# A change to a kernel

A Trainium2 kernel in raw Bass. Each change is traced through the code before it is run; then its result is given, and at the end why.

## The inputs

From the reference program:

~~~python
D_MODEL = 2048
BATCH = 1
SEQ = 256
DEPTH = 2
DEC_BATCH = 8
DEC_SEQ = 1
PAST_LEN = 2048
PAGE_SIZE = 128
RW_HD = 64
RW_W = D_MODEL // 4
RW_HEADS = RW_W // RW_HD
RW_LORA_W = 64
RW_LORA_A = 64
RW_LORA_V = 32
RW_LORA_G = 128
RW_P = 3 * RW_W + RW_LORA_W + RW_LORA_A + RW_LORA_G
RW_GN_EPS = 64e-5
RET_V = 128
RET_QK = 64
RET_W = 3 * D_MODEL // 8
RET_HEADS = RET_W // RET_V
RET_P = 2 * RET_HEADS * RET_QK + 2 * RET_W
ML_V = 128
ML_QK = 64
ML_W = D_MODEL - RW_W - RET_W
ML_HEADS = ML_W // ML_V
ML_P = 2 * ML_HEADS * ML_QK + 2 * ML_W + 2 * ML_HEADS
ML_GATE_CAP = 15.0
MIX_W = RW_W + RET_W + ML_W
P_TOTAL = RW_P + RET_P + ML_P
D_FF = ((8 * D_MODEL + 3 * 256 - 1) // (3 * 256)) * 256
CHUNK = 128
ROPE_BASE = 10000.0
LN_EPS = 1e-5
NORM_EPS = 1e-6
ALPHA = (2 * DEPTH) ** 0.25
BETA = (8 * DEPTH) ** -0.25
kernel_name = 'hymba_rwkv7_retnet_mlstm_step'
~~~

The reference program's inputs, by name, type and shape:

~~~text
x_prompt: float32 [1, 256, 2048]
x_sample: float32 [8, 1, 2048]
state_rw_shift: float32 [2, 8, 2048]
state_rw_wkv: float32 [2, 8, 8, 64, 64]
state_ret: float32 [2, 8, 6, 64, 128]
state_ml_c: float32 [2, 8, 6, 64, 128]
state_ml_n: float32 [2, 8, 6, 64]
state_ml_m: float32 [2, 8, 6]
ln0_g: float32 [2048]
ln0_b: float32 [2048]
w_in: float32 [2, 2048, 6412]
rw_mu: float32 [2, 1792]
rw_w0: float32 [2, 512]
rw_w2: float32 [2, 64, 512]
rw_a0: float32 [2, 512]
rw_a2: float32 [2, 64, 512]
rw_g2: float32 [2, 128, 512]
rw_kk: float32 [2, 512]
rw_ka: float32 [2, 512]
rw_rk: float32 [2, 512]
rw_lnx_g: float32 [2, 512]
rw_lnx_b: float32 [2, 512]
rw_v0: float32 [1, 512]
rw_v1: float32 [1, 2048, 32]
rw_vmu: float32 [1, 32]
rw_v2: float32 [1, 32, 512]
ml_ib: float32 [2, 6]
ml_fb: float32 [2, 6]
ml_norm: float32 [2, 768]
w_out: float32 [2, 2048, 2048]
ln1_g: float32 [2, 2048]
ln1_b: float32 [2, 2048]
w_gate: float32 [2, 2048, 5632]
w_up: float32 [2, 2048, 5632]
w_down: float32 [2, 5632, 2048]
ln2_g: float32 [2, 2048]
ln2_b: float32 [2, 2048]
~~~

## The kernel

This version passes the check below. Parts that the changes do not touch are left out, as marked.

~~~python
import numpy as np
import concourse.bass as bass
from concourse import mybir
F32 = mybir.dt.float32
F32R = mybir.dt.float32r
ALU = mybir.AluOpType
ACT = mybir.ActivationFunctionType
AX = mybir.AxisListType
D = 2048
SEQ, NS = 256, 8
T = SEQ + NS
TW = T + NS
TX = TW + 2
XW = -(-TX // 16) * 16
DEPTH = 2
KB = D // 128
# ... lines 17 to 31 left out
GC = 512
RING = 4
# ... lines 34 to 41 left out
TAIL = 12
IN_ORDER = (3, 4, 5, 6, 7, 0, 1, 2, TAIL, 8, 9, 10, 11)
IN_GROUPS = len(IN_ORDER)
OPEN, RET_FILL = 2, 5
# ... lines 46 to 51 left out
def constants():
    f = np.float32
    p, q = np.arange(128)[:, None], np.arange(128)[None, :]
    ident = (p == q)
# ... lines 56 to 94 left out
def build(nc, a, o):
    mm, tr = nc.tensor.matmul, nc.tensor.transpose
# ... lines 97 to 106 left out
    raw = put("w_raw", [128, RING, 2, GC])
    wh = put("w_hi", [128, RING, 2, GC], F32R)
    wl = put("w_lo", [128, RING, 2, GC], F32R)
# ... lines 110 to 126 left out
    ident, halves, ones = (base[:, i, :] for i in range(3))
    arena = -(-here[0] // 64) * 64
    def at(name, off, shape, dt=F32):
        assert arena + off + int(np.prod(shape[1:])) * 4 <= nc.sbuf_usable_end, name
        return nc.alloc_sbuf_tensor_at(name, shape, dt, offset=arena + off)
    BLK, BLW = T * 4, TW * 4
# ... lines 133 to 154 left out
    F_R = 2 * FB * HW * 4
    F_SG = F_R + KB * BLK
    F_GU = F_SG + 4 * BLK
# ... lines 158 to 160 left out
    R = at("resid", F_R, [128, KB, T])
    sg = at("sig_gate", F_SG, [128, 4, T])
# ... lines 163 to 171 left out
    P_LN = small[0]
    assert F_END + 1024 <= P_LN
    ln_s = little("ln_sum", [128, T])
    ln_m = little("ln_stat", [128, T])
    parts = at("row_parts", P_LN + T * 4, [128, T], F32R)
    prm_rows = [at("params_rows_first", F_SG, [PRM_ROWS, 128]), at("params_rows_next", F_R, [PRM_ROWS, 128])]
    prm0_tok = at("params0_rows", F_SG + 512, [32, 128])
# ... lines 179 to 211 left out
    shift_toks = [at("shift_rows_first", P_RET, [NS, D]), at("shift_rows_next", F_R + 512, [NS, D])]
    shift_out = at("shift_out", O_H + 2 * BLK, [1 + NS, D])
# ... lines 214 to 251 left out
    mdc = at("m_cdecay", B0 + 27296, [128, AP_])
    over_x = lambda name, off, shape: nc.alloc_sbuf_tensor_at(name, shape, F32, offset=x_at + off)
    X_L = KB * XW * 4
    gains = over_x("y_gains", 0, [128, 2, D])
    gains_s = at("y_gains_sample", F_END, [128, 2, 128])
    Y = over_x("y_tokens", X_L, [128, 2, D])
    ysm = over_x("y_sample_rows", X_L + 8 * D, [128, 128])
    ysq_s = over_x("y_sample_squares", X_L + 8 * D + 512, [128, 128])
# ... lines 260 to 269 stand in the diff
    xsq = at("x_sample_squares", 8 * D + 512, [128, 128])
    xcol = at("x_columns", 8 * D + 1024, [128, 64])
    st6 = xcol[:, 0:48].rearrange("p (t k) -> p t k", t=2)
    mv = xcol[:, 48:52].rearrange("p (t k) -> p t k", t=2)
    sd = xcol[:, 52:54]
    xm1, xnm, xm2, xsd = (xcol[:, 54 + i:55 + i] for i in range(4))
    sel_raw = at("selectors_loaded", P_RW, [128, AH + 4, 128])
    ps = nc.alloc_psum_tensor("psum", [128, 8, 512], F32)
    made = {}
    class Names:
        def __getattr__(self, name):
            if name not in made:
                made[name] = nc.alloc_semaphore(name)
            return made[name]
    S = Names()
    raw_loaded = [nc.alloc_semaphore(f"raw_loaded{i}") for i in range(RING)]
    tail_loaded = [nc.alloc_semaphore(f"tail_loaded{i}") for i in range(RING)]
    class Own:
        def __init__(self, eng, sem):
            self.eng, self.sem, self.n = eng, sem, 0
        def mark(self, ins):
            self.n += 1
            ins.then_inc(self.sem, 1)
            return self.n
        def __call__(self, ins):
            self.n += 1
            ins.then_inc(self.sem, 1)
# ... lines 297 to 301 left out
    def quarter(n, q):
        return R1[q][:, :, :] if n % 2 else R[:, 4 * q:4 * q + 4, :]
# ... lines 304 to 344 left out
    def finished(l, pos, n):
        before = l * sum(width(p) - 1 for p in range(OPEN, IN_GROUPS + 4)) + sum(width(p) - 1 for p in range(OPEN, pos))
        return before + n + 1
# ... lines 348 to 380 left out
    class Parts:
        def __init__(self, plan_, one, pos, slabs=GROUP_SLABS):
            self.i, self.one, self.goals, before = 0, one, {}, 0
            at_ = lambda tile: slab_of(pos, slabs, tile)
            for name, n in plan_.items():
                self.goals[name] = max(at_(before), at_(n) - 2, at_(max(n - 1, 0)) // slabs * slabs)
                before = n
# ... lines 388 to 402 left out
    with block:
        @block.sync
        def _(sp):
# ... lines 406 to 409 left out
            def load(s, j, src, k0, c0):
                free(s)
                sp.dma_start(raw[:, j % RING, :, :], src[:, k0:k0 + 2, ds(c0, GC)]).then_inc(raw_loaded[j % RING], 16)
# ... lines 413 to 415 left out
            for l in range(DEPTH):
# ... lines 417 to 424 left out
                for i in range(8 * IN_GROUPS):
                    s, group, k = slab0(l, 'in') + i, IN_ORDER[i // 8], 2 * (i % 8)
                    if group == TAIL:
                        free(s)
                        rj, c0 = raw[:, s % RING], TAIL * GC
                        sp.dma_start(rj[:, :, 0:262], win[:, k:k + 2, c0:c0 + 262]).then_inc(raw_loaded[s % RING], 16)
                        sp.dma_start(rj[:, :, 288:294], win[:, k:k + 2, c0 + 262:c0 + 268]).then_inc(tail_loaded[s % RING], 16)
                        if l:
                            sp.dma_start(rj[:, :, 320:352], v1[:, k:k + 2, :]).then_inc(tail_loaded[s % RING], 16)
                    else:
                        load(s, s, win, k, GC * group)
# ... lines 436 to 479 left out
                for part in ((2, 3, 4, 0, 1), (5, 6, 7)):
                    for g in range(4):
                        for j in part:
                            load(s, s, wo, 2 * j, g * GC)
# ... lines 484 to 516 left out
                with sp.Fori(1, FF_GROUPS) as it:
                    for j in range(16):
                        load(it * 16 + (slab0(l, 'up') + j), j, wg if j < 8 else wu, 2 * (j % 8), it * GC)
                wd = a['w_down'][l].rearrange("(k p) n -> p k n", p=128)
                if l + 1 < DEPTH:
                    with sp.Fori(0, 2) as it:
                        for j in range(2 * DOWN_SLABS):
                            load(it * (2 * DOWN_SLABS) + (slab0(l, 'down') + j), j, wd, 2 * (j % DOWN_SLABS),
                                 it * (2 * GC) + GC * (j // DOWN_SLABS))
                else:
                    for j in range(4 * DOWN_SLABS):
                        load(slab0(l, 'down') + j, j, wd, 2 * (j % DOWN_SLABS), GC * (j // DOWN_SLABS))
                        if j == 28:
                            sp.wait_ge(S.x_taken, 3)
                            sp.dma_start(mod8[:, :], a['c_mod8']).then_inc(S.start_loaded, 16)
# ... lines 532 to 544 stand in the diff
            sp.wait_ge(S.state_stored, 16 * 5 * DEPTH)
            sp.wait_ge(S.ml_stored, 16 * 10 * DEPTH)
        @block.tensor
        def _(pe):
            def product(s, j, g, k0, last_k, bh, bl, nt, blocks=4, ready=None, setat=None, plain=None):
                pe.wait_ge(S.lo_ready, s + 1)
                if plain is not None:
# ... lines 552 to 630 left out
            def to_rows(src, n, w, bank0, sem):
                for b in range(n):
                    last = tr(ps[0:w, bank0 + b // 4, 128 * (b % 4):128 * (b % 4) + 128], src(b), ident)
                last.then_inc(sem, 1)
            def turn_layer(l, bank, c0):
                pe.wait_ge(S.prm_loaded, 16 * (13 * (l + 1) + l))
                pr = PRM_ROWS if l else PRM_ROWS - 4
                tr(ps[:, bank, c0:c0 + pr], prm_rows[l][0:pr, :], ident[0:pr, 0:pr])
                pe.wait_ge(S.shift_loaded, 16 * (l + 1))
                for b in range(KB):
                    last = tr(ps[:, bank + 1, c0 + 8 * b:c0 + 8 * b + 8], shift_toks[l][:, 128 * b:128 * b + 128],
                              ident[0:NS, 0:NS])
                last.then_inc(S.layer_turned, 1)
            def early(n, s, g, nt):
                for j in range(16):
# ... lines 646 to 648 left out
                    if j == 1:
                        pe.wait_ge(S.ln_sum, n + 1)
                        mm(ps[:, 4, 0:T], ones, ln_s[:, :], start=True, stop=True).then_inc(S.ln_sum_all, 1)
                    if j == 6:
                        pe.wait_ge(S.ln_folded, n + 1)
# ... lines 654 to 656 left out
            def turn_rows(blk, bank0, n):
                for b in range(n):
                    bank = ps[:, bank0 + b // 2, 256 * (b % 2):256 * (b % 2) + 256]
                    for t in range(2):
                        last = tr(bank[:, 128 * t:128 * t + 128], x_tok[:, t, 128 * (blk + b):128 * (blk + b) + 128], ident)
# ... lines 662 to 664 left out
            tr(ps[:, 0, 0:32], prm0_tok[:, :], ident[0:32, 0:32]).then_inc(S.prm0_turned, 1)
            pe.wait_ge(S.ln_sum, 1)
            mm(ps[:, 1, 0:1], mod8[:, :], xm1, start=True, stop=True).then_inc(S.ln_sum_all, 1)
            pe.wait_ge(S.ln_folded, 1)
            mm(ps[:, 1, 1:2], mod8[:, :], xm2, start=True, stop=True).then_inc(S.ln_sumsq_all, 1)
            pe.wait_ge(S.ln_scaled, 1)
            turn_rows(0, 4, 2)
            turn_rows(2, 5, 2)
            pe.wait_ge(S.ln_scaled, 2)
            tr(ps[:, 1, 128:256], xs[:, :], ident).then_inc(S.x_turned, 1)
            turn_layer(0, 2, 0)
            pe.wait_ge(S.ln_scaled, 3)
            turn_rows(4, 6, 4)
            def attention(l, ml, n, bg):
# ... lines 679 to 682 left out
                for c in range(NCH):
# ... lines 684 to 691 left out
                    for p in range(AP_):
                        tr(ps[:, 4, 128 * p:128 * p + 128], kw[:, p, CH * c:CH * c + CH], ident)
                    for h in range(AH):
                        last = tr(ps[:, 5 + h // 4, 128 * (h % 4):128 * (h % 4) + 128],
                                  vT(h)[:, CH * c:CH * c + CH], ident)
# ... lines 697 to 737 left out
                for i in range(2 * AP_):
                    last = tr(ps[0:AH * NS, 4 + i // AP_, 128 * (i % AP_):128 * (i % AP_) + 128],
                              kvs[:, i].bitcast(F32).rearrange("p t c -> p (t c)"), ident)
# ... lines 741 to 789 left out
            for l in range(DEPTH):
# ... lines 791 to 794 left out
                else:
                    for j in range(8 * OPEN):
                        if j in (2, 4):
                            pe.wait_ge(S.ln_scaled, 3 + j // 2)
# ... lines 799 to 997 left out
                for c in range(NCH):
                    tr(ps[:, 7, 8 * c:8 * c + AH], row(0)[:, CH * c:CH * c + CH], ident[0:AH, 0:AH])
# ... lines 1000 to 1013 left out
                tr(ps[0:AP_ * NS + AP_, 7, 0:128], mnf[:, :], ident).then_inc(S.state_turned, 1)
# ... lines 1015 to 1042 left out
            def turn(blk, bank0, n=4):
                for b in range(n):
                    for t in range(2):
                        last = tr(ps[:, bank0 + t, 128 * b:128 * b + 128], R[:, blk + b, 128 * t:128 * t + 128], ident)
                return last
            for j in range(YB):
# ... lines 1049 to 1051 left out
                if j in (30, 50, 74):
                    pe.wait_ge(S.evacuated, g0 + g)
                    last = turn(4 * (g - 1), 4 * ((g - 1) % 2))
                    if g == 3:
                        for i, name in enumerate(('ln2_g', 'ln2_b')):
                            last = tr(ps[:, 2, 128 * i:128 * i + 128], gcol[:, i, :], ident)
                    last.then_inc(S.y_turned, 1)
                if j in (2 * DOWN_SLABS, 3 * DOWN_SLABS):
                    pe.wait_ge(S.y_rows, g - 1)
                product(s + j, j, g0 + g, 2 * (j % DOWN_SLABS), FB - 1, hh, hl, T, setat=4 * (g % 2))
            pe.wait_ge(S.y_rows, 3)
            for n in range(4):
# ... lines 1064 to 1073 left out
                        last = mm(out, w0, hh[:, k, 0:T], start=False, stop=(k == FB - 1))
                last.then_inc(S.slab_used, 1)
                if n:
                    pe.wait_ge(S.ln_scaled, 10 * DEPTH + n)
                    if n == 3:
                        pe.wait_ge(S.y_rows, 4)
                    turn(11 + n, 2 * ((n - 1) % 2), 1).then_inc(S.y_turned, 1)
# ... lines 1081 to 1093 stand in the diff
            A = nc.scalar.activation
            def hi4(s0):
                for j in range(RING):
                    act.wait_ge(raw_loaded[j], s0 * 4 + 16)
                    if not (isinstance(s0, int) and s0 < RING):
                        act.wait_ge(S.slab_used, s0 + (j - RING + 1))
                    A(wh[:, j, :, :], raw[:, j, :, :], ACT.Copy).then_inc(S.hi_ready, 1)
# ... lines 1101 to 1103 left out
            def hi1(s, turn=None):
# ... lines 1105 to 1108 left out
                A(wh[:, s % RING, :, :], raw[:, s % RING, :, :], ACT.Copy).then_inc(S.hi_ready, 1)
# ... lines 1110 to 1114 left out
            def behind(l, pos, plan_):
                def one(i):
                    at_, group = pos + i // 8, IN_ORDER[pos + i // 8]
                    for n in range(width(at_) if i % 8 == 7 else 0):
# ... lines 1119 to 1122 left out
                        if group < 3:
                            A(px[:, 4 * group + n, :], ps[:, n, 0:TW], ACT.Copy).then_inc(S.bank_free, 1)
                        elif group < 8:
                            A(pret[:, 4 * group - 14 + n, :], ps[:, n, 0:T], ACT.Copy).then_inc(S.bank_free, 1)
                        elif group == TAIL:
                            A(ptail[:, n, :], ps[:, n, 0:TW], ACT.Copy).then_inc(S.bank_free, 1)
                        else:
                            if group == 8 and n == 0:
                                act.wait_ge(S.a_done, 3 * l + 1)
                            A(pml[:, 4 * (group - 8) + n, :], ps[:, n, 0:T], ACT.Copy).then_inc(S.bank_free, 1)
# ... lines 1133 to 1135 left out
            act.dma_start(x_tok[:, 0:2, 0:D // 2], xp[:, :, 0:D // 2]).then_inc(S.x_loaded, 16)
            act.dma_start(x_tok[:, 0:2, D // 2:D], xp[:, :, D // 2:D]).then_inc(S.start_loaded, 16)
# ... lines 1138 to 1145 left out
            def early(n, s, gam_, bet_, ffn=None):
                def squares(q):
                    act.wait_ge(S.ln_centered, 4 * n + q + 1)
                    A(SQ[:, 4 * q:4 * q + 4, :], quarter(n, q), ACT.Square).then_inc(S.ln_squared, 1)
                def normal(i):
                    b0, b1 = PIECES[i]
                    act.wait_ge(S.slab_used, s + 8 + b1 // 2)
                    act.wait_ge(S.ln_scaled, 5 * n + i + 1)
                    Rp = piece(n, i)
                    for b in range(b1 - b0):
                        ins = A(Rp[:, b, :], Rp[:, b, :], ACT.Identity, scale=gam_(b0 + b), bias=bet_(b0 + b))
                    own(ins)
                    A(xh[:, b0:b1, 0:T], Rp, ACT.Copy).then_inc(S.x_hi_ready, 1)
# ... lines 1159 to 1168 left out
                A(ln_m[:, :], ps[:, 5, 0:T], ACT.Sqrt, bias=eps[:, 0:1], scale=1.0 / D).then_inc(S.ln_std, 1)
# ... lines 1170 to 1188 left out
            def attention(l, ml, n, bg):
                for c in range(NCH):
                    bg.to(f'turn{c}')
                    act.wait_ge(S.a_turned, 2 * n + c + 1)
                    A(ktok[:, c, :], ps[:, 4, 0:384], ACT.Copy)
                    A(vtok[:, c, 0:512], ps[:, 5, :], ACT.Copy)
                    A(vtok[:, c, 512:768], ps[:, 6, 0:256], ACT.Copy).then_inc(S.a_tok, 1)
# ... lines 1196 to 1210 left out
                A(kst[:, :, :].rearrange("p a k -> p (a k)"), ps[:, 4, 0:128 * AP_], ACT.Copy).then_inc(S.a_kv_ready, 1)
# ... lines 1212 to 1242 left out
                if ml:
                    act.wait_ge(S.a_normed, n + 1)
                    A(oh[:, 10:14, :], ay[:, 0:4, :], ACT.Copy).then_inc(S.a_out_hi, 1)
                    bg.step()
                    act.wait_ge(S.a_out, n + 1)
                    A(oh[:, 14:16, :], ay[:, 4:6, :], ACT.Copy).then_inc(S.a_out_hi, 1)
                    bg.to('spread1')
                else:
# ... lines 1251 to 1253 left out
                    A(oh[:, 4:10, :], ay[:, :, :], ACT.Copy).then_inc(S.a_out_hi, 1)
# ... lines 1255 to 1265 left out
            def first_high(j):
                act.wait_ge(raw_loaded[j], 16)
                A(wh[:, j, :, :], raw[:, j, :, :], ACT.Copy).then_inc(S.hi_ready, 1)
            def rows_in(blk, bank0, n, turned):
                act.wait_ge(S.x_turned, turned)
                for b in range(n):
                    c = 256 * (b % 2)
                    last = A(R[:, blk + b, 0:SEQ], ps[:, bank0 + b // 2, c:c + 256], ACT.Identity,
                             scale=prm0[:, blk + b:blk + b + 1], bias=prm0[:, 16 + blk + b:17 + blk + b])
                own(last)
            def high_in(i):
                b0, b1 = PIECES[i]
                A(xh[:, b0:b1, 0:T], piece(0, i), ACT.Copy).then_inc(S.x_hi_ready, 1)
            act.wait_ge(S.ln_sum_all, 1)
            own(A(xnm, ps[:, 1, 0:1], ACT.Copy, scale=-1.0 / D))
            A(xsq[:, :], xs[:, :], ACT.Square, bias=xnm).then_inc(S.ln_squared, 1)
            act.wait_ge(S.ln_sumsq_all, 1)
            A(xsd, ps[:, 1, 1:2], ACT.Sqrt, bias=eps[:, 0:1], scale=1.0 / D).then_inc(S.ln_squared, 1)
            act.wait_ge(S.ln_centered, 1)
# ... lines 1285 to 1304 left out
            for l in range(DEPTH):
# ... lines 1306 to 1314 left out
                A(shift_out[:, :].rearrange("p (a b) -> p a b", a=4), ps[0:1 + NS, 4:8, :], ACT.Copy).then_inc(S.state_rows, 1)
# ... lines 1316 to 1330 left out
                A(gate[:, :, :], ps[:, 4:8, 0:T], ACT.Copy).then_inc(S.rw_g_taken, 1)
# ... lines 1332 to 1356 left out
                for c in range(NCH):
# ... lines 1358 to 1360 left out
                    A(tok[:, :, :], ps[:, 4:7, :], ACT.Copy).then_inc(S.rw_tok, 1)
                    for name in ('pairs', 'more', 'l'):
                        bg.to(f'{name}{c}')
                    if n == 0:
                        act.wait_ge(S.rw_v_mixed, 1)
                        A(vfirst[:, :, :], px[:, 8:12, 0:T], ACT.Copy).then_inc(S.rw_v_first, 1)
                    act.wait_ge(S.rw_l, n + 1)
                    for g, r in enumerate((upper, lower)):
                        last = A(pairs(lm[r, :, :]), halves_of(4, CH, RW_HEADS)[r, :, :, 64 * g:64 * g + 64], ACT.Copy)
                    last.then_inc(S.rw_l_kept, 1)
                    A(pairs(lmx[lower, :, :]), halves_of(4, CH, RW_HEADS)[lower, :, :, 0:64], ACT.Copy).then_inc(S.rw_l_kept, 1)
                    for lev in range(6):
                        bg.to(f'x{c}.{lev}')
                        for q in range(2):
# ... lines 1375 to 1378 left out
                            last = A(xm[r, hs, 0:w], ps[r, 4 + q, 0:4 * w].rearrange("p (h i) -> p h i", i=w), ACT.Copy)
                            if lev:
                                last = A(tm[r, hs, :], ps[r, 6 + q, 0:256].rearrange("p (h i) -> p h i", i=64), ACT.Copy)
# ... lines 1382 to 1385 left out
                    A(pairs(wsb[:, :].rearrange("p (h v) -> p h v", v=64)), halves_of(6, 64, RW_HEADS), ACT.Copy).then_inc(S.rw_w_kept, 1)
                    bg.to(f'u{c}')
                    act.wait_ge(S.rw_u, n + 1)
                    A(usb[:, :], ps[:, 4, :], ACT.Copy, scale=-1.0).then_inc(S.rw_u_kept, 1)
# ... lines 1390 to 1411 left out
                A(oh[:, 0:4, :], yt[:, :, :], ACT.Copy).then_inc(S.rw_out_hi, 1)
                def out_one(i):
                    q = i // 5
                    for n in range(4 if i % 5 == 4 else 0):
# ... lines 1416 to 1419 left out
                        A(R1[q][:, n, :], ps[:, n, 0:T], ACT.Copy).then_inc(S.bank_free, 1)
# ... lines 1421 to 1433 left out
                A(nrow[:, :], ps[0:AP_ * NS + AP_, 7, 0:128], ACT.Copy).then_inc(S.state_rows, 1)
# ... lines 1435 to 1455 left out
                else:
                    s = slab0(l, 'down')
                    for g, (j, m) in enumerate(((4, 28), (32, 20), (52, 24), (76, 12))):
                        his(s + j, m)
                        if g == 3:
                            break
                        act.wait_ge(S.x_taken, 3)
                        act.wait_ge(S.y_turned, g + 1)
                        for t in range(2):
                            last = A(Y[:, t, GC * g:GC * g + GC], ps[:, 4 * (g % 2) + t, :], ACT.Copy)
                        if g == 2:
                            last = A(gains_s[:, :, :].rearrange("p a f -> p (a f)"), ps[:, 2, 0:256], ACT.Copy)
                        last.then_inc(S.y_rows, 1)
                    own(A(yroot, eps[:, 0:2], ACT.Sqrt))
# ... lines 1470 to 1481 stand in the diff
            A(ysq_s[:, :], ysm[:, :], ACT.Square, bias=nms).then_inc(S.ln_squared, 1)
            act.wait_ge(S.ln_sum_all, 2 * DEPTH + 2)
            A(sds, ps[:, 1, 129:130], ACT.Sqrt, bias=eps[:, 0:1], scale=1.0 / D).then_inc(S.ln_std, 1)
        @block.vector
        def _(dve):
            v = nc.vector
            own = Own(dve, S.dve_steps)
            TT, TS, STT = v.tensor_tensor, v.tensor_scalar, v.scalar_tensor_tensor
# ... lines 1490 to 1496 left out
            def lo4(s0, slots=range(RING)):
                for j in slots:
                    dve.wait_ge(S.hi_ready, s0 + (j + 1))
                    TT(wl[:, j, :, :], raw[:, j, :, :], wh[:, j, :, :].bitcast(F32), ALU.subtract).then_inc(S.lo_ready, 1)
            def lo1(s):
                dve.wait_ge(S.hi_ready, s + 1)
                TT(wl[:, s % RING, :, :], raw[:, s % RING, :, :], wh[:, s % RING, :, :].bitcast(F32),
                   ALU.subtract).then_inc(S.lo_ready, 1)
            def out_part(l, i):
                s0, g0 = slab0(l, 'out'), group0(l, 'out')
                if i > 5 and i % 5 == 1 and i < OUT_A + 2:
                    q = (i - 6) // 5
                    dve.wait_ge(S.bank_free, freed(l, OUT_POS + q))
                    for x in (xh, xl):
                        own(STT(R1[q][:, :, :], x[:, 4 * q:4 * q + 4, 0:T].bitcast(F32), ALPHA, R1[q][:, :, :], ALU.mult, ALU.add))
# ... lines 1512 to 1524 left out
            def columns(src, at_):
                src = src.rearrange("p (c k) -> p k c", c=2)
                own(v.tensor_copy(xh[:, :, at_:at_ + 2], src))
                own(TT(xl[:, :, at_:at_ + 2], src, xh[:, :, at_:at_ + 2].bitcast(F32), ALU.subtract))
            def plain_low(n, q, gam_):
                dve.wait_ge(S.x_hi_ready, hi_ready0(n) + q + 1)
                for b in range(4):
                    last = STT(xl[:, 4 * q + b, 0:T], quarter(n, q)[:, b, :], gam_(4 * q + b), xh[:, 4 * q + b, 0:T].bitcast(F32),
                               ALU.mult, ALU.subtract)
                last.then_inc(S.x_ready, 1)
            def unmix(s, b0, g, z, more=None):
# ... lines 1536 to 1540 left out
                for b in range(4):
                    last = STT(z[:, b, :], ln_s[:, :], gwb[:, b, 0:1], ps[:, b0 + b, 0:T], ALU.mult, ALU.subtract)
                last.then_inc(S.evacuated, 1)
                dve.wait_ge(S.evacuated, g)
            def early(n, s, gam_, first, second, third):
                v.tensor_reduce(ln_s[:, :], gu[:, :, :].rearrange("p b t -> p t b"), AX.X, ALU.add).then_inc(S.ln_sum, 1)
# ... lines 1547 to 1549 left out
                own(TS(ln_s[:, :], ps[:, 4, 0:T], 1.0 / D, None, ALU.mult))
                for q in range(4):
                    Rq = quarter(n, q)
                    TT(Rq, Rq, each(ln_s[:, :], 4), ALU.subtract).then_inc(S.ln_centered, 1)
# ... lines 1554 to 1563 left out
                dve.wait_ge(S.ln_centered, 4 * n + 4)
                def scale(i):
                    Rp = piece(n, i)
                    TT(Rp, Rp, each(ln_m[:, :], Rp.shape[1]), ALU.mult).then_inc(S.ln_scaled, 1)
                def low(i):
                    b0, b1 = PIECES[i]
                    dve.wait_ge(S.x_hi_ready, hi_ready0(n) + 4 + i + 1)
                    TT(xl[:, b0:b1, 0:T], piece(n, i), xh[:, b0:b1, 0:T].bitcast(F32), ALU.subtract).then_inc(S.x_ready, 1)
# ... lines 1572 to 1595 left out
            def mix(l, b0, n, i):
                p, d = px[:, b0:b0 + n, :], diff[:, 0:n, :]
                if i == 0:
                    own(TT(d[:, :, 1:SEQ], p[:, :, 0:SEQ - 1], p[:, :, 1:SEQ], ALU.subtract))
                if i == 1:
                    own(TS(d[:, :, 0:1], p[:, :, 0:1], -1.0, None, ALU.mult))
                if i == 2:
                    own(TT(d[:, :, SEQ:T], p[:, :, T:TW], p[:, :, SEQ:T], ALU.subtract))
# ... lines 1604 to 1620 left out
            def residual_x(blk):
                Rb = R[:, blk:blk + 4, :]
                own(TS(Rb, xh[:, blk:blk + 4, 0:T].bitcast(F32), ALPHA, None, ALU.mult))
                own(STT(Rb, xl[:, blk:blk + 4, 0:T].bitcast(F32), ALPHA, Rb, ALU.mult, ALU.add))
            def residual_group(used, blk, set_, g):
                Rb = R[:, blk:blk + 4, :]
# ... lines 1627 to 1630 left out
            def take_layer(l, bank, c0):
                dve.wait_ge(S.layer_turned, l + 1)
                npr = PRM_ROWS if l else PRM_ROWS - 4
                own(v.tensor_copy(prm2[:, l % 2, 0:npr], ps[:, bank, c0:c0 + npr]))
                sh = ps[:, bank + 1, c0:c0 + 128].rearrange("p (b s) -> p b s", s=NS)
                own(v.tensor_copy(xh[:, :, T:TW], sh))
                TT(xl[:, :, T:TW], sh, xh[:, :, T:TW].bitcast(F32), ALU.subtract).then_inc(S.layer_taken, 1)
            def fold(n, q):
# ... lines 1639 to 1642 left out
                else:
                    TT(a, a, b, ALU.add).then_inc(S.ln_folded, 1)
            def invert(n, sem):
# ... lines 1646 to 1648 left out
                TT(parts[32:32 + n, :], x, hi.bitcast(F32), ALU.subtract).then_inc(sem, 1)
            def attention(l, ml, n, bg):
                def then(ins):
                    own(ins)
# ... lines 1653 to 1677 left out
                TT(vs[:, :, 2, :].rearrange("p a (e b) -> p a e b", b=NS), vsp,
                   vs[:, :, 0, :].bitcast(F32).rearrange("p a (e b) -> p a e b", b=NS), ALU.subtract).then_inc(S.a_kv_sample, 1)
# ... lines 1680 to 1707 left out
                for p in range(AP_):
# ... lines 1709 to 1714 left out
                    else:
                        STT(sam[:, p, :, :], sam[:, p, :, :], gam[:, p:p + 1], kv, ALU.mult, ALU.add).then_inc(S.a_pair_done, 1)
# ... lines 1717 to 1754 left out
                if ml:
                    TT(ay[:, 4:6, :], ay[:, 4:6, :], ps[:, 4:6, 0:T], ALU.mult).then_inc(S.a_out, 1)
                    bg.step()
                    for i, hs in enumerate((slice(0, 4), slice(4, 6))):
                        dve.wait_ge(S.a_out_hi, 3 * l + 2 + i)
                        TT(ol[:, 10 + hs.start:10 + hs.stop, :], ay[:, hs, :], oh[:, 10 + hs.start:10 + hs.stop, :].bitcast(F32),
                           ALU.subtract).then_inc(S.a_done, 1)
                    bg.to('spread1')
                else:
# ... lines 1764 to 1769 left out
                    TT(ol[:, 4:10, :], ay[:, :, :], oh[:, 4:10, :].bitcast(F32), ALU.subtract).then_inc(S.a_done, 1)
# ... lines 1771 to 1775 left out
            def rows_scaled(q):
# ... lines 1777 to 1779 left out
                last.then_inc(S.ln_scaled, 1)
            def low_in(i):
                b0, b1 = PIECES[i]
                dve.wait_ge(S.x_hi_ready, i + 1)
                TT(xl[:, b0:b1, 0:T], piece(0, i), xh[:, b0:b1, 0:T].bitcast(F32), ALU.subtract).then_inc(S.x_ready, 1)
# ... lines 1785 to 1788 left out
            v.tensor_reduce(xm1, xs[:, :], AX.X, ALU.add).then_inc(S.ln_sum, 1)
# ... lines 1790 to 1792 left out
            v.tensor_reduce(xm2, xsq[:, :], AX.X, ALU.add).then_inc(S.ln_folded, 1)
# ... lines 1794 to 1796 left out
            last.then_inc(S.ln_centered, 1)
# ... lines 1798 to 1800 left out
            dve.sem_inc(S.ln_centered, 3)
# ... lines 1802 to 1805 left out
            TS(xs[:, :], xs[:, :], xnm, xsd, ALU.add, ALU.mult).then_inc(S.ln_scaled, 1)
# ... lines 1807 to 1826 left out
            for l in range(DEPTH):
# ... lines 1828 to 1914 left out
                if l:
# ... lines 1916 to 1927 left out
                    STT(ptail[r, 2, 0:T], diff[r, 0, :], vmu[r, :], ptail[r, 2, 0:T], ALU.mult, ALU.add).then_inc(S.rw_v_in, 1)
# ... lines 1929 to 1958 left out
                for c in range(NCH):
# ... lines 1960 to 1980 left out
                    STT(tm[:, :, :], tm[:, :, :], -1.0, each(ident2[:, :], RW_HEADS), ALU.mult, ALU.add).then_inc(S.rw_t_first, 1)
                    for lev in range(6):
# ... lines 1983 to 1993 left out
                        for q in range(2):
# ... lines 1995 to 2000 left out
                            else:
                                yx = ps[:, 6 + q, 0:128].rearrange("p (h b i) -> p h b i", h=4, i=2 << lev)
                                y = ym[:, hs, 0:64].rearrange("p h (b t i) -> p h b t i", t=2, i=2 << lev)[:, :, :, 1, :]
                                TT(y, y, yx, ALU.subtract).then_inc(S.rw_masked, 1)
# ... lines 2005 to 2036 left out
                own(TT(srw[:, :, :, :], srw[:, :, :, :], s1t[:, :, :, :], ALU.subtract))
# ... lines 2038 to 2048 left out
                STT(row(0), row(0), CAP, row(2), ALU.mult, ALU.subtract).then_inc(S.m_rows_c, 1)
# ... lines 2050 to 2071 left out
                STT(yt[:, :, :], ps[:, 4:8, 0:T], -1.0 / RW_HD, yt[:, :, :], ALU.mult, ALU.add).then_inc(S.rw_gn_c, 1)
                dve.wait_ge(S.m_rows_m, l + 1)
                then(v.tensor_copy(mparts[0:AH, 0, :], row(3)))
                then(TT(mparts[32:32 + AH, 0, :], row(3), mparts[0:AH, 0, :].bitcast(F32), ALU.subtract))
# ... lines 2076 to 2078 left out
                for c in range(NCH):
                    cs = slice(CH * c, CH * c + CH)
                    then(TS(row(1)[:, cs], row(0)[:, cs], row(3)[:, CH * c + CH - 1:CH * c + CH], None, ALU.subtract))
                then(TT(row(1)[:, SEQ:T], row(0)[:, SEQ:T], row(3)[:, SEQ:T], ALU.subtract))
                TT(row(4), row(4), row(3), ALU.subtract).then_inc(S.m_rows_x, 1)
# ... lines 2084 to 2089 left out
                for b in range(4):
                    last = STT(yt[:, b, :], yt[:, b, :], col(l, 'rw_lnx_g', b), bonus[:, b, :], ALU.mult, ALU.add)
# ... lines 2092 to 2095 left out
                TT(ol[:, 0:4, :], yt[:, :, :], oh[:, 0:4, :].bitcast(F32), ALU.subtract).then_inc(S.rw_done, 1)
                dve.wait_ge(S.bank_free, freed(l, IN_GROUPS - 1))
                bg = Parts(ml_plan, lambda i: out_part(l, i), OUT_POS, OUT_A // 4)
                then = (lambda ins: (own(ins), bg.step()))
                own(TS(pml[:, AP_:2 * AP_, 0:T], pml[:, AP_:2 * AP_, 0:T], 0.125, None, ALU.mult))
                dve.wait_ge(S.m_rows_e, l + 1)
                TT(mparts[32:32 + AH, 1, :], row(4), mparts[0:AH, 1, :].bitcast(F32), ALU.subtract)
                TT(mparts[32:32 + AH, 2, :], row(1), mparts[0:AH, 2, :].bitcast(F32), ALU.subtract).then_inc(S.m_rows_x, 1)
# ... lines 2104 to 2107 left out
                TT(ssb[:, :, :, :].rearrange("p c h i -> p h c i"), negm,
                   ps[:, 4:7, :].rearrange("p a (e c i) -> p (a e) c i", c=NCH, i=CH), ALU.subtract).then_inc(S.m_exp_in, 1)
# ... lines 2110 to 2118 left out
                then(v.tensor_reduce(mnc[:, :, :].rearrange("p c a -> p a c"),
                                    kw[:, :, 0:SEQ].rearrange("p a (c i) -> p a c i", i=CH), AX.X, ALU.add))
# ... lines 2121 to 2134 left out
                def gate_b():
                    dve.wait_ge(S.gate_sig, l * FF_GROUPS + 1)
                    for b in range(4):
                        last = STT(gu[:, b, :], gu[:, b, :], gwb[:, b, 1:2], sg[:, b, :], ALU.subtract, ALU.mult)
                    own(last)
                def up_a():
                    unmix(s1 + 16, 4, g1 + 2, sg)
                    own(TT(sg[:, :, :], sg[:, :, :], each(ln_m[:, :], 4), ALU.mult))
                    for b in range(4):
                        last = STT(gu[:, b, :], sg[:, b, :], gwb[:, b, 1:2], gu[:, b, :], ALU.subtract, ALU.mult)
# ... lines 2145 to 2148 left out
                    TT(hl[:, 0:4, 0:T], gu[:, :, :], hh[:, 0:4, 0:T].bitcast(F32), ALU.subtract).then_inc(S.hidden_ready, 1)
                early(2 * l + 1, s1, lambda b: col(l, 'ln1_g', b), gate_a, gate_b, up_a)
                dve.wait_ge(S.ml_stored, 160 * (l + 1))
                def hidden(it, turn=False):
# ... lines 2153 to 2168 left out
                    TT(hl[:, ds(it * 4, 4), 0:T], gu[:, :, :], hh[:, ds(it * 4, 4), 0:T].bitcast(F32), ALU.subtract).then_inc(S.hidden_ready, 1)
# ... lines 2170 to 2191 left out
                        lo4(s + 44, (3,))
                g = group0(l, 'down')
                dve.wait_ge(S.hidden_ready, FF_GROUPS * (l + 1))
                if l + 1 < DEPTH:
                    columns(cols(l, 'ln2_g', 2 * KB), TW)
                    own(v.memset(gu[:, :, :], 0.0))
                    down(slab0(l, 'down'), 0, g, True)
# ... lines 2199 to 2204 stand in the diff
                    lo4(s + 44, range(3))
                if k <= 16:
                    residual_x(k - 4)
                if k == 16:
                    dve.sem_inc(S.x_taken, 1)
                    for i, name in enumerate(('ln2_g', 'ln2_b')):
                        last = v.tensor_copy(gcol[:, i, :].rearrange("p (b s) -> p b s", s=NS), over(cols(l, name, KB), NS))
                    own(last)
                if k in (20, 40, 64):
                    i = (20, 40, 64).index(k)
                    Rb = R[:, 4 * i:4 * i + 4, :]
                    dve.wait_ge(S.slab_used, s + DOWN_SLABS * (i + 1))
                    TT(Rb, Rb, ps[:, 4 * (i % 2):4 * (i % 2) + 4, 0:T], ALU.add).then_inc(S.evacuated, 1)
# ... lines 2218 to 2261 stand in the diff
                    STT(ysm[:, :], ysm[:, :], sds, gains_s[:, 1, :], ALU.mult, ALU.add).then_inc(S.ln_folded, 1)
_NAMES = ['x_prompt', 'x_sample', 'state_rw_shift', 'state_rw_wkv', 'state_ret', 'state_ml_c', 'state_ml_n', 'state_ml_m',
          'ln0_g', 'ln0_b', 'w_in', 'rw_mu', 'rw_w0', 'rw_w2', 'rw_a0', 'rw_a2', 'rw_g2', 'rw_kk', 'rw_ka', 'rw_rk',
          'rw_lnx_g', 'rw_lnx_b', 'rw_v0', 'rw_v1', 'rw_vmu', 'rw_v2', 'ml_ib', 'ml_fb', 'ml_norm', 'w_out',
          'ln1_g', 'ln1_b', 'w_gate', 'w_up', 'w_down', 'ln2_g', 'ln2_b']
_OUTS = [('y_prompt', (1, SEQ, D)), ('y_sample', (NS, 1, D)),
         ('p_shift', (DEPTH, 1, D)), ('p_wkv', (DEPTH, 1, RW_HEADS, RW_HD, RW_HD)), ('p_ret', (DEPTH, 1, AH, 64, AV)),
         ('p_mlc', (DEPTH, 1, AH, 64, AV)), ('p_mln', (DEPTH, 1, AH, 64)), ('p_mlm', (DEPTH, 1, AH)),
         ('s_shift', (DEPTH, NS, D)), ('s_wkv', (DEPTH, NS, RW_HEADS, RW_HD, RW_HD)), ('s_ret', (DEPTH, NS, AH, 64, AV)),
# ... lines 2271 to 2286 left out
~~~

## The check

Each version is built for the chip and then run in the instruction-level simulator with its race detector on. The run must end, and the outputs must be finite and agree with the reference within bounds. A version can fail by a data race, a semaphore race, a deadlock, NaN or inf, wrong values, a read of memory that it has not written, or a refusal by the build. The simulator fills memory that was never written with NaN and refuses most reads of bytes that still belong to an earlier tile. The race detector takes semaphore waits and drains, with what follows from them, as order. Queue order serves between TensorE's matmuls and transposes, except in the row-tile case below; on another engine it does not order a compute instruction's write after an earlier compute instruction's read, whatever the distance. It also counts as data races, when nothing orders them, two engines on one PSUM bank and 32-partition quadrant, reads included; two matmuls from different row tiles of one tiling mode into one bank and quadrant; and two Pool instructions in which different Q7 cores both read or both write the same 16 partitions, the cores being counted from each operand's start partition. A wait on an engine's compute instruction covers its earlier compute instructions. Most reads of SBUF or PSUM bytes last written under another tensor's name are refused, padding included.

## Change 1, to the kernel above

~~~diff
--- before.py
+++ after.py
@@ -260,10 +260,13 @@
     gcol = over_x("y_gain_columns", 8 * D, [128, 2, 128])
     mod8 = at("same_sample", P_LN, [128, 128])
     rsm = at("y_sample_columns", P_LN + 512, [128, 128])
-    ycol = at("y_columns", P_LN + T * 4, [128, 40, 2])
-    yst = ycol[:, 0:30, :].rearrange("p a b -> p (a b)").rearrange("p (t k) -> p t k", t=2)
-    ymv, ysd, yroot = ycol[:, 30:32, :], ycol[:, 32, :], ycol[:, 33, :]
-    sm1, nms, sm2, sds = (ycol[:, 34 + i, 0:1] for i in range(4))
+    ycol = at("y_columns", P_LN + T * 4, [128, 46, 2])
+    yst = ycol[:, 0:36, :].rearrange("p a b -> p (a b)").rearrange("p (t k) -> p t k", t=2)
+    ymv, ysd, yroot = ycol[:, 36:38, :], ycol[:, 38, :], ycol[:, 39, :]
+    sm1, nms, sm2, sds = (ycol[:, 40 + i, 0:1] for i in range(4))
+    ymr = ycol[:, 44:46, :]
+    yrow = over_x("y_mean_rows", 8 * D + 1024, [2, 256])
+    gain_rows = at("y_gain_rows", F_SG, [2, D])
     YB = 4 * DOWN_SLABS - 4
     x_tok = at("x_rows", 0, [128, 2, D])
     xs = at("x_sample_rows", 8 * D, [128, 128])
@@ -532,13 +535,14 @@
                             for i, name in enumerate(('ln2_g', 'ln2_b')):
                                 row_ = a[name][l].rearrange("(o d) -> o d", o=1).to_broadcast([128, D])
                                 sp.dma_start(gains[:, i, :], row_).then_inc(S.start_loaded, 16)
-            for t in range(2):
-                for q in range(4):
-                    sp.wait_ge(S.ln_folded, 2 * DEPTH + 4 * t + q + (2 if 4 * t + q > 4 else 1))
-                    sp.dma_start(o['y_prompt'][0, 128 * t:128 * t + 128, GC * q:GC * q + GC], Y[:, t, GC * q:GC * q + GC]).then_inc(S.y_stored, 16)
-                    if 4 * t + q == 4:
-                        sp.wait_ge(S.ln_folded, 2 * DEPTH + 6)
-                        sp.dma_start(o['y_sample'][:, 0, :].rearrange("s (b c) -> b s c", c=128), ysm[:, :]).then_inc(S.y_stored, 16)
+                                sp.dma_start(gain_rows[i:i + 1, :], a[name][l].rearrange("(o d) -> o d", o=1)).then_inc(S.start_loaded, 16)
+            for i in range(8):
+                if i == 7:
+                    sp.wait_ge(S.ln_folded, 2 * DEPTH + 8)
+                    sp.dma_start(o['y_sample'][:, 0, :].rearrange("s (b c) -> b s c", c=128), ysm[:, :]).then_inc(S.y_stored, 16)
+                t, c = i // 4, GC * (i % 4)
+                sp.wait_ge(S.ln_folded, 2 * DEPTH + i + (2 if i == 7 else 1))
+                sp.dma_start(o['y_prompt'][0, 128 * t:128 * t + 128, c:c + GC], Y[:, t, c:c + GC]).then_inc(S.y_stored, 16)
             sp.wait_ge(S.y_stored, 16 * 9)
             sp.wait_ge(S.shift_stored, 32 * DEPTH)
             sp.wait_ge(S.rw_stored, 16 * 4 * DEPTH)
@@ -1081,13 +1085,28 @@
             pe.wait_ge(S.ln_scaled, 10 * DEPTH + 4)
             pe.wait_ge(S.y_rows, 5)
             turn(15, 2, 1).then_inc(S.y_turned, 1)
+            pe.wait_ge(S.start_loaded, 128)
+            def shifted(i):
+                if i >= 4:
+                    pe.wait_ge(S.ln_folded, 2 * DEPTH + i - 3)
+                mm(ps[:, 4 + i % 4, :], yrow[0:2, 128 * (i // 4):128 * (i // 4) + 128], gain_rows[0:2, GC * (i % 4):GC * (i % 4) + GC],
+                   start=True, stop=True).then_inc(S.y_turned, 1)
+            pe.wait_ge(S.ln_centered, 8 * DEPTH + 1)
+            for t in range(2):
+                last = tr(ps[0:2, 3, 256 + 128 * t:384 + 128 * t], ymr[:, t, :], ident)
+            last.then_inc(S.y_turned, 1)
+            pe.wait_ge(S.y_rows, 8)
+            shifted(0)
+            shifted(1)
             pe.wait_ge(S.ln_scaled, 10 * DEPTH + 5)
-            pe.wait_ge(S.y_rows, 6)
             tr(ps[:, 0, 128:256], rsm[:, :], ident).then_inc(S.y_turned, 1)
-            pe.wait_ge(S.start_loaded, 96)
+            shifted(2)
+            shifted(3)
             for i, x in enumerate((sm1, sm2)):
                 pe.wait_ge(S.ln_sum, 2 * DEPTH + 2 + i)
                 mm(ps[:, 1, 128 + i:129 + i], mod8[:, :], x, start=True, stop=True).then_inc(S.ln_sum_all, 1)
+                shifted(4 + 2 * i)
+                shifted(5 + 2 * i)
         @block.scalar
         def _(act):
             own = Own(act, S.act_steps)
@@ -1470,12 +1489,14 @@
             for n in range(4):
                 act.wait_ge(S.y_turned, 4 + n)
                 c = 3 * GC + 128 * n
-                for t in range(1 if n == 3 else 2):
+                for t in range(2):
                     last = A(Y[:, t, c:c + 128], ps[:, 2 * (n % 2) + t, 0:128], ACT.Copy)
                 last.then_inc(S.y_rows, 1)
             act.wait_ge(S.ln_sum, 2 * DEPTH + 1)
             A(ysd, ymv[:, :, 1], ACT.Sqrt, bias=eps[:, 0:1]).then_inc(S.ln_std, 1)
             act.wait_ge(S.y_turned, 8)
+            A(yrow[0:2, :], ps[0:2, 3, 256:512], ACT.Copy).then_inc(S.y_rows, 1)
+            act.wait_ge(S.y_turned, 11)
             A(ysm[:, :], ps[:, 0, 128:256], ACT.Copy).then_inc(S.y_rows, 1)
             act.wait_ge(S.ln_sum_all, 2 * DEPTH + 1)
             own(A(nms, ps[:, 1, 128:129], ACT.Copy, scale=-1.0 / D))
@@ -2199,6 +2220,11 @@
                     down(slab0(l, 'down') + 2 * DOWN_SLABS, 8, g + 2, True)
             s, g0 = slab0(DEPTH - 1, 'down'), group0(DEPTH - 1, 'down')
             l = DEPTH - 1
+            def gained(c0, c1):
+                for t in range(2):
+                    last = TT(Y[:, t, c0:c1], Y[:, t, c0:c1], gains[:, 0, c0:c1], ALU.mult)
+                own(last)
+            own(v.memset(ymr[:, :, 1], 1.0))
             for k in range(4, 4 * DOWN_SLABS, 4):
                 lo4(s + k, (3,) if k == 44 else range(RING))
                 if k == 40:
@@ -2218,44 +2244,49 @@
                     dve.wait_ge(S.evacuated, g0 + i + 1)
                 if k in (48, 68, 80):
                     q = (48, 68, 80).index(k)
+                    if q == 0:
+                        dve.wait_ge(S.start_loaded, 128)
                     dve.wait_ge(S.y_rows, q + 1)
                     for t in range(2):
-                        v.bn_stats(yst[:, t, 6 * q:6 * q + 6], Y[:, t, GC * q:GC * q + GC])
+                        ins = v.bn_stats(yst[:, t, 6 * q:6 * q + 6], Y[:, t, GC * q:GC * q + GC])
+                    own(ins)
+                    gained(GC * q, GC * q + GC)
             for n in range(4):
                 dve.wait_ge(S.slab_used, s + YB + n + 1)
                 Rb = R[:, 12 + n, :]
                 TT(Rb, Rb, ps[:, 4 + n, 0:T], ALU.add).then_inc(S.ln_scaled, 1)
-            dve.wait_ge(S.ln_scaled, 10 * DEPTH + 4)
-            v.tensor_copy(rsm[:, :].rearrange("p (b s) -> p b s", s=NS), R[:, :, SEQ:T]).then_inc(S.ln_scaled, 1)
-            dve.wait_ge(S.y_rows, 6)
-            for t in range(2):
-                v.bn_stats(yst[:, t, 18:24], Y[:, t, 3 * GC:3 * GC + 384])
-            dve.wait_ge(S.y_turned, 7)
-            own(v.tensor_copy(Y[:, 1, 3 * GC + 384:], ps[:, 3, 0:128]))
-            v.bn_stats(yst[:, 1, 24:30], Y[:, 1, 3 * GC + 384:])
-            dve.wait_ge(S.y_rows, 7)
-            own(v.bn_stats(yst[:, 0, 24:30], Y[:, 0, 3 * GC + 384:]))
+                if n == 2:
+                    dve.wait_ge(S.y_rows, 5)
+                    for t in range(2):
+                        ins = v.bn_stats(yst[:, t, 18:24], Y[:, t, 3 * GC:3 * GC + 256])
+                    own(ins)
+                    gained(3 * GC, 3 * GC + 256)
+            for n in (2, 3):
+                dve.wait_ge(S.y_turned, 4 + n)
+                for t in range(2):
+                    ins = v.bn_stats(yst[:, t, 12 + 6 * n:18 + 6 * n], ps[:, 2 * (n - 1) % 4 + t, 0:128])
+            own(ins)
             for t in range(2):
                 last = v.bn_aggr(ymv[:, t, :], yst[:, t, :])
             last.then_inc(S.ln_sum, 1)
-            dve.wait_ge(S.y_rows, 8)
-            v.tensor_reduce(sm1, ysm[:, :], AX.X, ALU.add).then_inc(S.ln_sum, 1)
+            dve.wait_ge(S.ln_scaled, 10 * DEPTH + 4)
+            v.tensor_copy(rsm[:, :].rearrange("p (b s) -> p b s", s=NS), R[:, :, SEQ:T]).then_inc(S.ln_scaled, 1)
             dve.wait_ge(S.ln_std, 2 * DEPTH + 1)
             own(v.reciprocal(ysd, ysd))
-            dve.wait_ge(S.start_loaded, 96)
-            before = None
-            for i in range(9):
-                if i < 8:
-                    y, g = Y[:, i // 4, GC * (i % 4):GC * (i % 4) + GC], gains[:, :, GC * (i % 4):GC * (i % 4) + GC]
-                    made = own.mark(STT(y, y, ymv[:, i // 4, 0:1], g[:, 0, :], ALU.subtract, ALU.mult))
-                if i:
-                    dve.wait_ge(S.dve_steps, before[0])
-                    STT(before[1], before[1], before[2], before[3][:, 1, :], ALU.mult, ALU.add).then_inc(S.ln_folded, 1)
-                before = (made, y, ysd[:, i // 4:i // 4 + 1], g) if i < 8 else None
-                if i == 2:
+            STT(ymr[:, :, 0], ymv[:, :, 0], -1.0, ysd, ALU.mult, ALU.mult).then_inc(S.ln_centered, 1)
+            dve.wait_ge(S.y_rows, 7)
+            gained(3 * GC + 256, 4 * GC)
+            for i in range(8):
+                t, c = i // 4, GC * (i % 4)
+                dve.wait_ge(S.y_turned, (9, 10, 12, 13, 14, 15, 16, 17)[i])
+                STT(Y[:, t, c:c + GC], Y[:, t, c:c + GC], ysd[:, t:t + 1], ps[:, 4 + i % 4, :], ALU.mult, ALU.add).then_inc(S.ln_folded, 1)
+                if i == 1:
+                    dve.wait_ge(S.y_rows, 9)
+                    v.tensor_reduce(sm1, ysm[:, :], AX.X, ALU.add).then_inc(S.ln_sum, 1)
+                if i == 3:
                     dve.wait_ge(S.ln_squared, 8 * DEPTH + 1)
                     v.tensor_reduce(sm2, ysq_s[:, :], AX.X, ALU.add).then_inc(S.ln_sum, 1)
-                if i == 5:
+                if i == 6:
                     dve.wait_ge(S.ln_std, 2 * DEPTH + 2)
                     own(v.reciprocal(sds, sds))
                     own(STT(ysm[:, :], ysm[:, :], nms, gains_s[:, 0, :], ALU.add, ALU.mult))
~~~

### Trace

1. Hunks in order.
- Hunk 1: `ycol` grows from [128,40,2] to [128,46,2] (320 to 368 bytes). `yst` gets 36 values per t, and `ymv`, `ysd`, `yroot` and the sample columns shift. New names are `ymr` (44:46), `yrow` at x_at+8D+1024, [2,256], and `gain_rows` at F_SG, [2,D].
- Hunk 2 (sync): two more DMAs load `gain_rows` on `start_loaded`; the stores are reordered.
- Hunk 3 (tensor): mean transposes go to bank 3, eight `shifted` matmuls to banks 4..7, and the wait becomes 128.
- Hunk 4 (scalar): the n=3 copy covers both t; `yrow` is copied from bank 3; `ysm` waits for `y_turned` 11.
- Hunks 5 and 6 (vector): `gained`, the memset of `ymr`, statistics from PSUM, and the final STT reading banks 4..7.

2. Algebra. The old result is (y-mean)*g*rstd+b. The new one is y*g*rstd + (-mean*rstd)*g + 1*b. `ymr[:, t, 0]` is -mean*rstd and `ymr[:, t, 1]` is 1. The transpose of `ymr[:, t, :]`, [128,2], gives [2,128] at bank 3 columns 256+128t. `yrow` row 0 holds the shift and row 1 holds ones. `gain_rows` row 0 is g and row 1 is b. The K=2 matmul has lhsT [2,128] and rhs [2,512], so the output is [128,512], one bank. The identity agrees.

3. Indices of `ycol`: 36 pairs are 72 values, so t=2, k=36, six groups of six. Groups 0 to 2 come from q, group 3 from 18:24, n=2 uses 36:42 and n=3 would use 42:48.
The code writes `yst[:, t, 12 + 6 * n:18 + 6 * n]`: n=2 gives 24:30 and n=3 gives 30:36. The first reading is corrected, and every group is filled. Counts are 3*512+256+128+128=2048. `bn_aggr` over groups of unequal size was already used before (512, 384, 128).

4. `gained` and statistics order. Are the statistics taken before the gain? At k=48, `bn_stats` runs for both t, `own(ins)` follows the second, and the TT then writes Y in place. The lines defining `Own.__call__` after `then_inc` are partly left out (297 to 301); the contrast with `mark`, which returns the count, and the use `own(TS(Rb..))` followed by a dependent `own(STT(Rb..))`, show that it waits. A wait on the second covers the first, so the write after read is ordered. The two `gained` TTs touch different t and end in `own`.

5. `gains` and `start_loaded`. The waits count 128. The old code waited for 96. Two more DMAs add 32, giving 128. The increments sit in the loop beside the `gains` ones, so all eight are needed for 128. The vector wait at k=48 comes before any use. The DMAs are issued at a point after j==28 in the last down loop, under a condition partly in lines left out. Could this wait deadlock? If the DMAs follow a load beyond those that the vector engine has released at k=48, the answer could be yes. The context shows the indentation inside `if j == ...`; `x_taken` 3 is met at k==16. Y writes at g=0 wait for `x_taken` 3 as well, and lo4 at k=48 covers slabs 48 to 51. A load of slab j needs slab j-4 consumed, so issue up to about j=52 is reached. The exact j stands in a line left out, so no finding rests on it.

6. `gain_rows` at F_SG, [2,2048], takes 8192 bytes per partition on partitions 0 and 1. `sg` spans 4*BLK = 4*264*4 = 4224 bytes from F_SG, and F_GU = F_SG + 4224. So `gain_rows` covers `sg` and 3968 bytes of `gu`. `gu` is [.., 4, T], 4224 bytes by the same size. Are `sg` and `gu` dead in the last layer's down phase? The `gu` memset stands under `if l + 1 < DEPTH`, so the last layer has none. The last readers are `hidden`, which ends in `hidden_ready`, and the vector wait `dve.wait_ge(S.hidden_ready, FF_GROUPS * (l + 1))`. The DMA must follow them. SP waits for `x_taken` 3 at j==28. The vector `sem_inc(S.x_taken, 1)` at k==16 comes after its own waits, `evacuated` among them at other places. The scalar engine's sigmoids on `sg`/`gu` precede `hidden_ready`, which the TT on `gu` raises. Ordered, if the third increment is the k==16 one or another within down.

7. `yrow` at x_at+8D+1024 = x_at+17408, [2,256], 1024 bytes, ends at 18432. `gcol` is at 8D = 16384, [128,2,128], 1024 bytes, ending at 17408. `gains` takes 16384 bytes at 0. X_L = KB*XW*4: TX = 274, XW = 288, so 16*288*4 = 18432, where `Y` begins. `yrow` ends exactly there. The old bytes are `xh`; who last reads them? `residual_x` reads `xh` to block 12, done before `x_taken`. `yrow` is written after `y_turned` 8, long after.

8. `ycol` grows in P_LN + T*4 over `parts`, which is T*4 = 1056 bytes wide; 368 fits. The early memset of `ymr` sits before k=4, in the last down phase. Is `parts` still being read by TensorE then? `ymr[:, :, 1]` covers byte offsets 352 to 367 of `parts`, across partitions 0 to 127. `parts` is written by `invert` and read by TensorE's broadcast matmuls before the up phase, and `ln_m` stands in the same bytes. The vector engine later waits on `slab_used` and `hidden_ready` results, and those matmuls follow on TensorE's queue; the wait on a later instruction covers earlier ones. Another tenant would be `mod8` at P_LN (512) and `rsm` at P_LN+512 to 1024, while `ycol` starts at P_LN+1056. No overlap.

9. `y_turned` count. TensorE: g=1,2,3 gives 1..3; n=1,2,3 gives 4..6; turn(15) gives 7. Then the mean transposes give 8, shifted(0) 9, shifted(1) 10, the rsm transpose 11, shifted(2) 12, shifted(3) 13, shifted(4) to (7) 14 to 17. The vector tuple is (9,10,12,13,14,15,16,17). Scalar waits 8 then 11. All agree.

10. `y_rows`. g=0..2 gives 1..3; the n loop gives 4..7; `yrow` 8; `ysm` 9. PE waits 5 before turn(15), then 8. Vector waits 5 at n==2, 7 before the last gain, 9 before sm1. Agree. The old PE `y_rows` 6 wait before the rsm transpose into bank 0 is gone, yet `y_rows` 8 now precedes it.

11. Banks at n=2,3. turn(11+n) uses bank 2*((n-1)%2): n=1 bank 0, n=2 bank 2, n=3 bank 0, turn(15) bank 2. Scalar n reads 2*(n%2): n=0 bank 0, n=1 bank 2, n=2 bank 0, n=3 bank 2. Vector reads `2 * (n - 1) % 4 + t`: n=2 gives 2*1%4 = 2, n=3 gives 4%4 = 0. The data for scalar n=2 (block 14) is in bank 0 and n=3 (block 15) in bank 2.
So vector n=2, after `y_turned` 6, reads bank 2 while block 14 stands in bank 0. Bank 2 then holds block 13 or 15. For n=3 it reads bank 0, block 14. If bank 2 holds 15, the two are only swapped and the aggregate is right; if it holds 13, values err. More certain is the ordering.

12. Order test at n=2. `dve.wait_ge(S.y_turned, 6)` covers the block 14 turn only. Turn(15) into banks 2 and 3 carries 7 and waits only for `ln_scaled` and `y_rows` 5. `y_rows` 5 is scalar's copy of block 13. Nothing orders the vector `bn_stats` on banks 2 and 3 against PE's write of banks 2 and 3. Is it a deliberate swap to avoid scalar, which copies bank 0 at n=2? Scalar n=2 waits for `y_turned` 6 and reads banks 0 and 1; vector reads 2 and 3 so as to keep apart. But for that the vector would need `y_turned` 7. 13. Correction of weight to steps 11 and 12: both `ln_scaled` 10*DEPTH+4 and `y_rows` 5 precede turn(15), and the vector engine has itself passed both before its `bn_stats`. So PE's write of banks 2 and 3 and the vector read may run together, and no wait on `y_turned` 7 or `y_rows` 6/7 stands before the n=2 reads. For n=3, the vector waits for `y_turned` 7 and reads banks 0 and 1 while scalar's n=2 copies of banks 0 and 1 (from `y_turned` 6, ending in `y_rows` 6) are unordered with it. Scalar's n=3 copies of banks 2 and 3 are likewise unordered with the vector reads. The Trainium skill's PSUM page says that two engines on one bank and quadrant collide, reads included.

14. Remaining places. The mean transposes into bank 3 wait for `ln_centered` 8*DEPTH+1, which follows `ln_std` from scalar after its copies, so bank 3 is clear. `shifted(4)` on bank 4 waits for `ln_folded` 2*DEPTH+1, after the first STT; `shifted(7)` waits for +4. The first shifted matmuls follow the vector adds of banks 4 to 7 through `ln_scaled`. The final STT has one PSUM tensor input, with `ysd` a pointer scalar, which is legal. In the loop, i=6 ends at `ln_folded` 7, the sample STT gives 8 and i=7 gives 9; SP waits 8 for the sample and 9 for the last. Agree.

15. Weighing. The algebra, `y_turned`, `y_rows` and store counts agree. The fault met first is the direct statistics read from PSUM: the vector's n=2 read of banks 2 and 3 has no order with turn(15)'s write, and the n=2, n=3 reads have none with scalar's copies of the same banks. This holds whatever the timing, since no semaphore links them. Wrong statistics are possible behind it, but the race detector meets the pair first. The forecast is a data race.

Verdict before the run: it fails with a data race (chance of passing: 4 in 100).

### Result

The version failed with a data race.

~~~text
PsumBankConflict: PSUM bank conflict (core 0): PE WRITE(psum) and the earlier DVE READ(psum) both use PSUM bank 2, partitions 0-31, and nothing orders them: the earlier instruction is DVE instruction #1750 and engine PE is only synchronized with DVE instructions through #1749.
Prior Instruction I-24153 : DVE BNStats wait:S[y_turned]>=6 out=[dt.float32@y_columns_172_set+24:[[92, 128], [1, 6]]] in=[dt.float32@psum_set+1024:[[4096, 128], [1, 128]]] 
Current Instruction I-18736 :  PE Matmult wait:S[y_rows]>=5 out=[dt.float32@psum_set+1024:[[4096, 128], [1, 128]]] in=[dt.float32@base_tables_57_set:[[384, 128], [1, 128]], dt.float32@resid_79_set+3960:[[4224, 128], [1, 128]]] start_tensor_calc=True stop_tensor_calc=True is_transpose=True tile_size=(128, 128) tile_position=(0, 0) 
~~~

## Trying a fix

Steps 11 to 13 found it: `BNStats`, DVE #1750, reads bank 2 after `y_turned` 6, unordered with PE's `turn(15, 2, 1)` after `y_rows` 5. A repair needs block 14 from banks 0 and 1, block 15 from 2 and 3, each after scalar's copy: `y_rows` 6, 7.

~~~diff
--- before.py
+++ after.py
@@ -2263,7 +2263,7 @@
                     gained(3 * GC, 3 * GC + 256)
             for n in (2, 3):
-                dve.wait_ge(S.y_turned, 4 + n)
+                dve.wait_ge(S.y_rows, 4 + n)
                 for t in range(2):
-                    ins = v.bn_stats(yst[:, t, 12 + 6 * n:18 + 6 * n], ps[:, 2 * (n - 1) % 4 + t, 0:128])
+                    ins = v.bn_stats(yst[:, t, 12 + 6 * n:18 + 6 * n], ps[:, 2 * (n % 2) + t, 0:128])
             own(ins)
             for t in range(2):
~~~

`y_rows` 6 and 7 follow both the transposes and the scalar copies, so each pair of banks is read by one engine at a time. `turn(15, 2, 1)` writes banks 2 and 3 while the vector engine waits or reads 0 and 1. Scalar reaches both counts without `ln_sum`, so no cycle arises. The later bank 3 transposes wait for `ln_centered`. The remaining risk is a hidden fault in the reuse of `parts`, `sg` or `gu`. Chance of passing: 85 in 100.

The patched version passed the check.

The run confirms that the chosen banks and the waits for `y_rows` 6 and 7 leave no conflict and give values within bounds; the patched version was not run on a chip. The patch cures the fault, the swapped banks included. It keeps the statistics from PSUM but gives up their overlap with scalar's copies of the same block. The later `dve.wait_ge(S.y_rows, 7)` is now redundant. The bank edit was not tested alone.

## Why change 1 failed

Two engines may not use one PSUM bank and 32-partition quadrant without order, reads included. The rule is in the message and in the Trainium skill's PSUM page, where it is a hardware error that can corrupt data: a chip is exposed too (not run). Before the change the vector engine read, of the turned blocks 12 to 15 in PSUM, only block 15's bank 3, after `y_turned` 7, and scalar left that bank out for n=3; the statistics all came from `Y`.

The trace in hindsight. The forecast was right. Step 12 decided it, with the bank arithmetic of step 11; step 13 rightly added the scalar reads. Step 8 is false: "covers byte offsets 352 to 367" holds for all of `ymr`, while `ymr[:, :, 1]` is bytes 356 to 359 and 364 to 367. Step 13 says the vector engine "has itself passed both"; it waits for `y_rows` 5, but its wait for `ln_scaled` 10*DEPTH+4 stands after the statistics, and before them it had only issued that increment. Step 7's "to block 12" names only the first block of the last `residual_x` call, which reads blocks 12 to 15. Step 5 is false where it puts the condition and the exact j in left-out lines: the hunk at line 532 follows the printed `mod8` load directly, so the `gains` and `gain_rows` DMAs stand under `if j == 28:`. Steps 4 and 6 rested partly on left-out lines. The patched version keeps the `start_loaded` and `gain_rows` lines, so those doubts did not stop that run. It no longer has the swapped banks of step 11 or the scalar overlap of step 13.

To carry over. When a reader of alternating PSUM banks is added on another engine or moves there, tabulate for each turn the bank, block and semaphore count. Check that the write of that block, the next write to that bank and any other engine's read of it, in the same 32-partition quadrants, are ordered with the new reader.
